# A change to a kernel

A Trainium2 kernel in raw Bass. Each change is traced through the code before it is run; then its result is given, and at the end why.

## The inputs

From the reference program:

~~~python
D_MODEL = 1024
BATCH = 1
SEQ = 1024
DEPTH = 2
ATTN_WIDTH = D_MODEL // 2
CONV_CHANNELS = D_MODEL - ATTN_WIDTH
V_HEAD_DIM = 64
N_HEADS = ATTN_WIDTH // V_HEAD_DIM
QK_NOPE_DIM = 64
QK_ROPE_DIM = 32
QK_HEAD_DIM = QK_NOPE_DIM + QK_ROPE_DIM
Q_LORA_RANK = 384
KV_LORA_RANK = 256
CONV_GROUPS = 8
CONV_KERNEL = 3
D_FF = 4 * D_MODEL
PLE_DIM = 256
ROPE_THETA = 10000.0
Q_BLOCK = 128
EPS = 1e-6
IN_SPLITS = (Q_LORA_RANK, KV_LORA_RANK, QK_ROPE_DIM, CONV_CHANNELS, CONV_CHANNELS, CONV_CHANNELS)
IN_WIDTH = sum(IN_SPLITS)
kernel_name = "hybrid_mla_shortconv_sandwich_encoder"
_drawn_inputs = setup_inputs
def setup_inputs(seed: int = 0) -> dict:
    key = jax.random.key(seed)
    ks = jax.random.split(key, 24)
    f32 = jnp.float32
    def w(k, shape, fan_in):
        return jax.random.normal(k, shape, f32) * (fan_in ** -0.5)
    def gain(k, dim):
        return 1.0 + 0.02 * jax.random.normal(k, (DEPTH, dim), f32)
    return {
        "x": jax.random.normal(ks[0], (BATCH, SEQ, D_MODEL), f32),
        "p": jax.random.normal(ks[1], (DEPTH, BATCH, SEQ, PLE_DIM), f32),
        "g_pre_mix": gain(ks[2], D_MODEL),
        "w_in": w(ks[3], (DEPTH, D_MODEL, IN_WIDTH), D_MODEL),
        "g_q_a": gain(ks[4], Q_LORA_RANK),
        "w_q_b": w(ks[5], (DEPTH, Q_LORA_RANK, N_HEADS * QK_HEAD_DIM), Q_LORA_RANK),
        "g_kv_a": gain(ks[6], KV_LORA_RANK),
        "w_kv_b": w(ks[7], (DEPTH, KV_LORA_RANK, N_HEADS * (QK_NOPE_DIM + V_HEAD_DIM)), KV_LORA_RANK),
        "w_conv": w(ks[8], (DEPTH, CONV_KERNEL, CONV_CHANNELS), CONV_KERNEL),
        "g_attn_out": gain(ks[9], ATTN_WIDTH),
        "g_conv_out": gain(ks[10], CONV_CHANNELS),
        "w_out": w(ks[11], (DEPTH, ATTN_WIDTH + CONV_CHANNELS, D_MODEL), ATTN_WIDTH + CONV_CHANNELS),
        "g_post_mix": gain(ks[12], D_MODEL),
        "g_pre_mlp": gain(ks[13], D_MODEL),
        "w_mlp_up": w(ks[14], (DEPTH, D_MODEL, D_FF), D_MODEL),
        "w_mlp_down": w(ks[15], (DEPTH, D_FF, D_MODEL), D_FF),
        "g_post_mlp": gain(ks[16], D_MODEL),
        "g_pre_ple": gain(ks[17], D_MODEL),
        "w_ple_gate": w(ks[18], (DEPTH, D_MODEL, D_MODEL), D_MODEL),
        "w_ple_proj": w(ks[19], (DEPTH, PLE_DIM, D_MODEL), PLE_DIM),
        "g_post_ple": gain(ks[20], D_MODEL),
    }
def setup_inputs(seed=0):
    import zlib
    import numpy as np
    out = dict(_drawn_inputs(seed))
    spreads = {}
    factors = {'g_q_a': 5.512,
     'g_kv_a': 3.125,
     'g_attn_out': 4.783,
     'g_conv_out': 5.129,
     'g_post_mix': 3.526,
     'g_pre_mlp': 3.687,
     'g_post_mlp': 4.165,
     'g_pre_ple': 8.0,
     'g_post_ple': 4.534}
    for name, (base, spread) in spreads.items():
        noise = np.random.default_rng([zlib.crc32(name.encode()), seed]).standard_normal(out[name].shape)
        drawn = base * np.exp(spread * noise) if base else spread * noise
        out[name] = __import__('jax').numpy.asarray(drawn.astype(out[name].dtype))
    for name, factor in factors.items():
        out[name] = (out[name] * factor).astype(out[name].dtype)
    return out
~~~

## The kernel

This version passes the check below. Parts that the changes do not touch are left out, as marked.

~~~python
import math
from contextlib import ExitStack
import concourse.bass as bass
import numpy as np
from concourse import mybir
DEPTH, SEQ, D = 2, 1024, 1024
P = 128
HALF = 512
DC = D // P
HEADS, NOPE, ROPE, V_DIM = 8, 64, 32, 64
QK = NOPE + ROPE
Q_RANK, KV_RANK = 384, 256
# ... lines 13 to 18 left out
SLOTS = 4
# ... lines 20 to 35 left out
STEPS = SEQ // P
# ... lines 37 to 81 left out
        for first, half in ((U_LEAD, 0), (D_LEAD, 2), (D_LAST, 2)):
# ... lines 83 to 107 left out
def uses_until(turn):
    return sum(u[0] <= turn for u in USED)
# ... lines 110 to 130 left out
def outputs_of(taker, n):
    return sum(taker_of(w) == taker for w, _ in IN_OUTS[:n])
# ... lines 133 to 150 left out
    return [(word.split(".")[0],) + tuple(int(n) for n in word.split(".")[1:]) for word in text.split()]
ATT_PE = steps("""
turn.0.0.0 turn.0.0.1 score.0.2 kv.1.0 score.0.3 turn.0.1.0 turn.0.1.1 pv.-1.3.0 kv.1.1 pv.-1.3.1 turn.0.2.0
turn.0.2.1 score.0.4 pv.0.0.0 turn.0.3.0 turn.0.3.1 score.0.5 pv.0.0.1 var.-1.1 v.1 turn.0.4.0 score.0.6 q.1.0
turn.0.4.1 score.0.7 pv.0.1.0 pv.0.1.1 turn.0.5.0 turn.0.5.1 mix.0.0 q.1.1 turn.0.6.0 turn.0.6.1 mix.0.1
score.1.0 pv.0.2.0 turn.0.7.0 turn.0.7.1 mix.1.0 var.0.0 pv.0.2.1 score.1.1
# ... lines 157 to 171 stand in the diff
copy_out.0 high.26 copy_out.1 square_out.0 copy_out.2 square_out.1 copy_out.3 high.27 square_out.2
square_out.3 copy_out.4 square_out.4 copy_out.5 square_out.5 copy_out.6 high.28 square_out.6 high.29
copy_out.7 square_out.7 copy_out.8 square_out.8 copy_out.9 square_out.9 high.30 post.0.0 copy_out.10
square_out.10 chunk.0.0.0 high.31 copy_out.11 chunk.0.0.1 square_out.11 high.32 copy_out.12 chunk.0.0.2
high.33 chunk.0.0.3 copy_out.13 high.34 chunk.0.0.4 copy_out.14 chunk.0.0.5 chunk.0.0.6 copy_out.15
chunk.0.0.7 high.35 pre_high.0.0 square_out.12 square_out.13 pre.0.0 square_out.14 high.36 hidden.0.0 square_out.15
high.37 post_high.0.1 hidden.0.1 high.38 post.0.1 hidden.1.0 chunk.0.1.0 high.39 hidden.1.1 chunk.0.1.1 chunk.0.1.2 copy.0
copy.1 copy.2 chunk.0.1.3 chunk.0.1.4 high.40 copy.3 copy.4 copy.5 chunk.0.1.5 chunk.0.1.6
chunk.0.1.7 copy.6 copy.7 high.41 pre.0.1
# ... lines 181 to 187 left out
rest.0.0 sum_out.15 value.0.1 low.37 post_low.0.1 rest.0.1 value.1.0 low.38 add_x.0.1.0 rest.1.0 add_x.0.1.1 value.1.1
chunk.0.1.0 low.39 rest.1.1 add_x.0.1.2 chunk.0.1.1 add_x.0.1.3 chunk.0.1.2 add_x.0.1.4 sum_chunk.0.1.1
# ... lines 190 to 194 left out
hidden.0.1 unit.2 hidden.0.7 square.1.1 hidden.0.4 hidden.0.5 hidden.0.6 square.1.0 hidden.0.2 unit.3 hidden.0.3
square.2.1 part.0 square.2.0 hidden.1.1 unit.4 hidden.1.7 square.3.1 hidden.1.4 hidden.1.5 hidden.1.6 part.1 part.2
part.3 part.4 part.5 part.6 square.3.0 hidden.1.2 hidden.1.3 square.4.1 square.4.0 part.7 part.8 part.9 part.10
part.11 part.12 part.13 part.14 part.15 part.16 part.17 part.18 part.19 part.20 part.21 part.22 part.23 part.24
part.25 part.26 part.27 unit.5
""")
BIG_DVE = steps("""
hidden.0.1 sum.0.7 unit.2 hidden.0.7 value.1.1 hidden.0.4 sum.0.5 sum.0.6 hidden.0.5 hidden.0.6 value.1.0 hidden.0.2
sum.0.3 unit.3 hidden.0.3 value.2.1 part.0 value.2.0 hidden.1.1 sum.1.7 unit.4 hidden.1.7 value.3.1 hidden.1.4 sum.1.5
sum.1.6 hidden.1.5 hidden.1.6 part.1 part.2 part.3 part.4 part.5 part.6 value.3.0 hidden.1.2 sum.1.3 hidden.1.3
value.4.1 value.4.0 part.7 use.0 part.8 use.1 part.9 use.2 part.10 use.3 part.11 part.12 use.4 part.13 use.5
part.14 use.6 part.15 part.16 use.7 part.17 use.8 part.18 use.9 part.19 part.20 use.10 part.21 use.11 part.22
use.12 part.23 part.24 use.13 part.25 part.26 use.14 part.27 use.15 use.16 unit.5 use.17 use.18 use.19
# ... lines 208 to 217 left out
high.98 hidden.30.0 high.99 post.1.0 hidden.30.1 chunk.1.0.0 chunk.1.0.1 high.100 high.101 hidden.31.0 chunk.1.0.2
chunk.1.0.3 high.102 high.103 hidden.31.1 chunk.1.0.4 chunk.1.0.5 square_down.1.0 high.104 chunk.1.0.6 square_down.1.1
high.105 chunk.1.0.7 square_down.1.2 embed.0 high.106 embed.1 square_down.1.3 embed.2 high.107 embed.3 square_down.1.4
square_down.1.5 embed.4 embed.5 square_down.1.6 square_down.1.7 embed.6 embed.7 high.108 embed.8 embed.9 embed.10
high.109 pre.1.0 embed.11 embed.12 embed.13 embed.14 high.110 embed.15 high.111 post.1.1 chunk.1.1.0 high.112
# ... lines 223 to 336 left out
for square in SQUARES:
# ... lines 338 to 352 left out
def encoder(nc, x_in, w_units, w_head, p_in, gains, table, consts, out):
# ... lines 354 to 359 left out
    def sem(name):
        return ctx.enter_context(nc.semaphore(name))
# ... lines 362 to 365 left out
    with ctx:
        den = sb("den", [P, 2, STEPS], f32)
# ... lines 368 to 374 left out
        wh = sb("wh", [P, SLOTS, 8, P], f32r)
# ... lines 376 to 378 left out
        wl = sb("wl", [P, SLOTS, 8, P], f32r)
# ... lines 380 to 387 left out
        sq = sb("sq", [P, 2, HALF], f32)
# ... lines 389 to 395 left out
        ones_r = sb("ones_r", [P, 4, P], f32r)
# ... lines 397 to 401 left out
        sb("rest", [P, 8], f32)
        ident, ones, blocks = cst[:, 0, :], ones_r[:, 0, :].bitcast(f32), ones_r[:, 1, :].bitcast(f32)
        HA, HB = 5, 7
        with ExitStack() as att:
# ... lines 406 to 425 left out
            of = sb("of", [P, HALF], f32, att)
            yh = sb("yh", [P, HALF], f32r, att)
            yl = sb("yl", [P, HALF], f32r, att)
# ... lines 429 to 443 left out
        ps = ctx.enter_context(nc.psum_tensor("ps", [P, 8, HALF], f32))
# ... lines 445 to 447 left out
        sums = dram("sums", [DEPTH * HEADS * 2, HALF], f32)
# ... lines 449 to 533 left out
        s_exp = sem("s_exp")
# ... lines 535 to 538 left out
        o_sq = sem("o_sq")
        o_copy = sem("o_copy")
        o_sum = sem("o_sum")
        den2_zero = sem("den2_zero")
        o_sq_hi = sem("o_sq_hi")
        o_sq_lo = sem("o_sq_lo")
        den_flat = sem("den_flat")
        den_sq = sem("den_sq")
# ... lines 547 to 552 stand in the diff
        o_y = sem("o_y")
        o_hi = sem("o_hi")
        o_lo = sem("o_lo")
        mix_in = sem("mix_in")
        mix_56 = sem("mix_56")
        mix_out = sem("mix_out")
        mix_copy = sem("mix_copy")
# ... lines 560 to 673 left out
        def head_unit(a, low):
            ring, held = ((wh, hh), (wl, hl))[low]
            return held[:, HB, 0:HEAD_UNIT].rearrange("p (k m) -> p k m", k=5) if a else ring[:, HEAD_SLOT, 0:5, :]
        def rows(a):
            return slice(a * V_DIM, (a + 1) * V_DIM)
        def high_at(h, a, t):
# ... lines 680 to 687 stand in the diff
            if L < 0 or (kind, k, t) not in TWO_PASSES or (L + 1 == DEPTH and k == 2):
                return 0
            return L * len(TWO_PASSES) + TWO_PASSES.index((kind, k, t)) + 1
        def raw_of(L, w):
            if w in BESIDE:
                i = BESIDE.index(w)
# ... lines 694 to 712 left out
        def half_of(ring, slot):
            return ring[:, slot, :, :].rearrange("p k m -> p (k m)").rearrange("p (k n) -> p k n", k=2)
        block = ctx.enter_context(nc.Block())
        @block.sync
        def _(sp):
# ... lines 718 to 748 left out
            def load_x(i):
                part = slice(2 * i, 2 * i + 2) if i < 4 else slice(4 * (i - 4), 4 * (i - 4) + 4)
                t = i // 4
                sp.dma_start(x[:, t, part, :], x_in[:, part, hs(t)]).then_inc(x_first[i], 16)
# ... lines 753 to 763 left out
            def store_x(L, t, i, pieces=2):
                n = DC // pieces
                part = slice(n * i, n * i + n)
# ... lines 767 to 770 left out
                sp.dma_start(out[:, part, hs(t)], x[:, t, part, :]).then_inc(x_stored[t], 16)
# ... lines 772 to 784 left out
            for L in range(DEPTH):
# ... lines 786 to 817 left out
                def store_attention(j, a, t):
                    sp.wait_ge(o_lo, L * 2 * HEADS + j * 4 + a * 2 + t + 2)
                    for src, dst in ((yh, mix_hi), (yl, mix_lo)):
                        sp.dma_start(dst[j, rows(a), hs(t)],
                                     src[rows(a), :].bitcast(f32)).then_inc(mix_stored, 16)
                def store_sums(h, t):
                    O = (L * HEADS + h) * 2 + t
                    sp.wait_ge(den_turn, O + 1)
                    for b in range(4):
                        sp.dma_start(sums[O].rearrange("(s b i) -> b s i", s=4, b=4)[b],
                                     dent[32 * b:32 * b + 4, t, :]).then_inc(den_out, 16)
# ... lines 829 to 837 stand in the diff
                load_head(2)
                for h in range(HEADS):
                    if 0 < h < HEADS - 1:
                        store_attention((h - 1) // 2, (h - 1) % 2, 0)
                    store_sums(h, 0)
                    load_sums(h, 0)
                    if h + 3 < HEADS:
# ... lines 845 to 885 left out
        def _(pe):
# ... lines 887 to 890 left out
            def unit_output(bank, slot, t, ready=None, order=range(DC)):
                for n, k in enumerate(order):
                    if ready is not None:
                        ready(k)
                    last = split_product(ps[:, bank, :], wh[:, slot, k, :], wl[:, slot, k, :],
                                         hh[:, k, hs(t)], hl[:, k, hs(t)], n == 0, n == DC - 1)
                return last
            def first_part(n, part):
                unit_ready(0, n)
                for k in part:
                    pe.wait_ge(pre_lo, pre_at(0, -1) * 16 + k + 1)
                    last = split_product(ps[:, n, :], wh[:, n, k, :], wl[:, n, k, :],
                                         hh[:, k, hs(0)], hl[:, k, hs(0)], k == 0, k == DC - 1)
                return last
            def kr_output(bank, slot, t):
                for k in range(DC):
                    nc.tensor.matmul(ps[:, bank, :], wl[:, slot, k, :], hh[:, k, hs(t)], start=k == 0, stop=False)
                    last = nc.tensor.matmul(ps[:, bank, :], wh[:, slot, k, :], hl[:, k, hs(t)], start=False, stop=k == DC - 1)
                return last
            def two_tiles(bank, slot, m, moving_hi, moving_lo, start=True, stop=True):
                for k in range(2):
                    tile = 2 * (m % 4) + k
                    last = split_product(ps[:, bank, :], wh[:, slot, tile, :], wl[:, slot, tile, :],
                                         moving_hi[:, k, :], moving_lo[:, k, :], start and k == 0, stop and k == 1)
                return last
            def two_passes(dst, ones, hi, lo):
                nc.tensor.matmul(dst, ones.bitcast(f32r), hi, start=True, stop=False)
                return nc.tensor.matmul(dst, ones.bitcast(f32r), lo, start=False, stop=True)
            def unit_ready(L, w):
                pe.wait_ge(w_lo, unit_split(L, w))
            def pre_stats(L, k, t):
# ... lines 922 to 925 left out
                if total:
                    pe.wait_ge(total_lo, total)
                    two_passes(ps[:, 7, :], ones_r[:, 0, :], rpre_r[:, t, :], sum_r[:, t, :]).then_inc(pre_stat, 1)
                else:
                    nc.tensor.matmul(ps[:, 7, :], ones, (xacc, tmp)[t][:, :], start=True, stop=True).then_inc(pre_stat, 1)
            def post_stats(L, k, t):
# ... lines 932 to 935 left out
                if total:
                    pe.wait_ge(total_lo, total)
                    two_passes(ps[:, 6, :], ones_r[:, 0, :], rpre_r[:, 1, :], accy_r[:, t, :]).then_inc(post_stat, 1)
# ... lines 939 to 948 left out
            for L in range(DEPTH):
                R = pre_at(L, -1)
                def conv_stat(j, t):
                    if j < TWO_PASS:
# ... lines 953 to 955 left out
                        two_passes(ps[:, 4 + t, :], ones_r[:, 1, :], cvr_r[:, t, :], cvs_r[:, t, :]).then_inc(cv_stat, 1)
# ... lines 957 to 961 left out
                def lora_stat(i):
# ... lines 963 to 965 left out
                    two_passes(ps[:, 6, :], ones_r[:, 0, :], sum_r[:, i % 2, :], accy_r[:, i % 2, :]).then_inc(lr_stat, 1)
# ... lines 967 to 1016 left out
                def keys_and_values(h, a, t, bank):
                    if t == 0:
                        pe.wait_ge(stage_lo, L * STAGES + h + 2)
                    for k in range(KVC):
                        last = split_product(ps[:, bank, :], head_unit(a, 0)[:, 3 + k, :], head_unit(a, 1)[:, 3 + k, :],
                                             hh[:, QC + k, hs(t)], hl[:, QC + k, hs(t)], k == 0, k == KVC - 1)
                    last.then_inc(kv_out, 1)
                def queries(h, a, t, bank):
                    for k in range(QC):
                        last = split_product(ps[:, bank, :], head_unit(a, 0)[:, k, :], head_unit(a, 1)[:, k, :],
                                             hh[:, k, hs(t)], hl[:, k, hs(t)], k == 0, k == QC - 1)
                    last.then_inc(q_out, 1)
                def values_by_token(h, a, t, bank):
                    pe.wait_ge(v_f, (L * HEADS + h) * 2 + 2)
                    for c in range(STEPS):
                        last = nc.tensor.transpose(ps[:, bank, c * V_DIM:(c + 1) * V_DIM],
                                                   accy[V_DIM:P, c // 4, (c % 4) * P:(c % 4 + 1) * P], cst[V_DIM:P, 0, V_DIM:P])
                    last.then_inc(v_out, 1)
                def scores(h, a, s):
# ... lines 1036 to 1047 left out
                    for kb in range(2):
                        last = split_product(ps[:, 2 * (s % 2) + kb, :], hh[:, HA + a, tok], hl[:, HA + a, tok],
                                             kh[:, a, hs(kb)], kl[:, a, hs(kb)], True, True)
                    last.then_inc(s_out, 1)
                def transposes(h, s, b):
# ... lines 1053 to 1060 left out
                    for c in range(4):
                        last = nc.tensor.transpose(ps[:, 4 + b, c * P:(c + 1) * P],
                                                   pr[:, s % 2, (4 * b + c) * P:(4 * b + c + 1) * P], ident)
                    last.then_inc(t_out, 1)
                def values(h, a, G, part):
                    H = L * HEADS + h
                    if part == 0:
                        pe.wait_ge(t_lo, 2 * step(L, h, 2 * G + 2))
                    if (h, G, part) == (0, 0, 0):
                        pe.wait_ge(v_zero, L + 1)
                    if (G, part) == (0, 0):
# ... lines 1072 to 1074 left out
                        else:
                            pe.wait_ge(o_ln, H * 2 - 1)
                    if (G, part) == (2, 0):
                        if h + 1 < HEADS:
                            pe.wait_ge(q_f, H * 2 + 4)
                        else:
                            pe.wait_ge(o_ln, H * 2)
                    dst = ps[:, 6 + G // 2, (G % 2) * 256:(G % 2 + 1) * 256]
                    for c in range(4 * part, 4 * part + 4):
                        nc.tensor.matmul(dst, vv[:, a, c, V_DIM:3 * V_DIM], pth[:, G % 2, c, :], start=c == 0, stop=False)
                        last = nc.tensor.matmul(dst, vv[:, a, c, 0:2 * V_DIM], ptl[:, G % 2, c, :], start=False, stop=c == 7)
                    if part == 1:
                        last.then_inc(pv_out, 1)
# ... lines 1088 to 1094 stand in the diff
                    for i, k in enumerate(order):
                        last = split_product(ps[:, n % 4, :], wh[:, slot, k, :], wl[:, slot, k, :],
                                             hh[:, k, hs(t)], hl[:, k, hs(t)], start and i == 0, stop and i == len(order) - 1)
                    return last
                def mix_first(n, piece):
                    if piece == 0:
# ... lines 1101 to 1106 left out
                def attend(h):
                    for kind, o, *n in head_steps(h, ATT_PE):
# ... lines 1109 to 1113 left out
                        elif kind == "kv":
                            if n[0] == 0:
                                if h:
                                    pe.wait_ge(o_ln, H * 2 - 1)
# ... lines 1118 to 1126 left out
                        elif kind == "q":
                            if n[0]:
                                pe.wait_ge(q_f, H * 2 + 3)
                            elif h:
                                pe.wait_ge(o_ln, H * 2)
# ... lines 1132 to 1175 left out
                def product(G, n):
# ... lines 1177 to 1194 left out
                    for c in range(2):
                        tile = 2 * (r % RING) + c
                        at = (2 + tile // 8, tile % 8)
                        last = split_product(ps[:, bank + n % 2, :], wh[:, at[0], at[1], :], wl[:, at[0], at[1], :],
                                             hidden_part(c, k, 0), hidden_part(c, k, 1), c == 0, c == 1)
                    last.then_inc(down_out, 1)
# ... lines 1201 to 1216 left out
                def two_groups(q, at, bank_free):
                    pe.wait_ge(up_lo, whole_at(L, q, 1))
                    for ms in MERGED:
                        for m in ms:
# ... lines 1221 to 1223 left out
                            last = two_tiles(4 + m - ms[0], slot_of(at[0] + m // 4), m, gh[:, :, hs(0)], gl[:, :, hs(0)], stop=False)
                        last.then_inc(half_out, 1)
                        for k in range(2):
                            if ms[0] == 0:
                                pe.wait_ge(up_lo, whole_at(L, q + 1, k))
                            for m in ms:
                                if m % 4 == 0 and k == 0:
                                    unit_ready(L, at[1] + m // 4)
                                last = one_tile(4 + m - ms[0], slot_of(at[1] + m // 4), m, k)
                                if k:
                                    last.then_inc(down_out, 1)
# ... lines 1235 to 1284 left out
                def embed(n):
# ... lines 1286 to 1290 left out
                    two_tiles(bank, slot_of(E_OF[m // 4]), m, half_of(wh, p_slot), half_of(wl, p_slot)).then_inc(e_out, 1)
# ... lines 1292 to 1322 left out
        def _(act):
# ... lines 1324 to 1327 left out
            def copy(dst, src, **more):
                return nc.scalar.activation(dst, src, ACT.Copy, **more)
            def split_unit(L, w):
# ... lines 1331 to 1340 left out
                if is_kr(w):
                    part = raw_of(L, w).rearrange("p (k m) -> p k m", k=DC)[:, :, NOPE:P]
                    copy(wl[:, slot_of(w), :, NOPE:P], part).then_inc(kr_both, 1)
                    copy(wh[:, slot_of(w), :, NOPE:P], part).then_inc(w_hi, 1)
                    return
                copy(wh[:, slot_of(w), :, :].rearrange("p k m -> p (k m)"), raw_of(L, w)).then_inc(w_hi, 1)
            def split_stage(L, k, dst):
                act.wait_ge(stage_in, (L * STAGES + k) * 16 + 16)
                copy(dst, stage[:, 0:dst.shape[1]]).then_inc(stage_hi, 1)
            taken = []
            def square(e, src):
# ... lines 1352 to 1360 left out
                nc.scalar.activation(dst, src, ACT.Square).then_inc(squared, 1)
            def split_head(L, h, a):
                split_stage(L, h, head_unit(a, 0).rearrange("p k m -> p (k m)"))
            def factor(dst, bank, width, stat, ln, r, count, bias=eps, part=slice(None)):
                act.wait_ge(stat, count)
                more = {} if bias is None else {"bias": bias[:, :]}
                nc.scalar.activation(dst, ps[part, bank, :], ACT.Ln, scale=1.0 / width, **more).then_inc(ln, 1)
                act.wait_ge(ln, count)
                nc.scalar.activation(dst, dst, ACT.Exp, scale=-0.5).then_inc(r, 1)
            def high_of_total(L, kind, k, t):
                group = (L + 1, "pre", -1, t) if (kind, k) == ("pre", 2) else (L, kind, k, t)
                act.wait_ge(*sum_at(last_of(*group)))
                copy(rpre_r[:, t if kind == "pre" else 1, :], sum_of(group + (0,))).then_inc(total_hi, 1)
# ... lines 1374 to 1377 left out
            def pre_chunk(L, k, t, c):
# ... lines 1379 to 1385 left out
                copy(hh[:, c, hs(t)], x[:, t, c, :], scale=gv[:, g_at + c:g_at + c + 1]).then_inc(pre_hi, 1)
# ... lines 1387 to 1390 left out
            def in_copy(L, n):
# ... lines 1392 to 1396 left out
                if kind == "C":
                    if j:
                        act.wait_ge(u_raw, L * 8 + 2 * (j - 1) + t + 1)
                    copy(cc[:, hs(t)], ps[:, IN_BANK[n], :]).then_inc(in_act, 1)
                else:
                    if j >= 2:
                        act.wait_ge(cv_raw, L * 4 + j - 1)
                    copy(bb[:, j % 2, hs(t)], ps[:, IN_BANK[n], :]).then_inc(in_act, 1)
            def conv_squares(L, j):
                for t in range(2):
                    act.wait_ge(cv_done, L * 6 + 2 * j + t + 1)
                    nc.scalar.activation(cvs[:, t, :], cv[:, hs(t)], ACT.Square).then_inc(cv_sq, 1)
# ... lines 1409 to 1418 left out
            for L in range(DEPTH):
                if L == 0:
                    factor(rpre[:, 0, :], 7, D, pre_stat, pre_ln, pre_r, 1)
                for n in range(8 if L else 0, len(IN_OUTS)):
# ... lines 1423 to 1432 left out
                    if kind == "kr":
                        act.wait_ge(in_out, L * 36 + n + 1)
                        copy(sq[NOPE:P, 1, :], ps[0:NOPE, IN_BANK[n], :]).then_inc(kr_copy, 1)
# ... lines 1436 to 1439 left out
                        for a in range(2):
                            copy(kh[NOPE:P, a, hs(t)], kr[NOPE:P, :]).then_inc(kr_hi, 1)
# ... lines 1442 to 1454 left out
                    for i in range(4):
                        if LSTAT_AT[i] - 1 == n:
# ... lines 1457 to 1459 left out
                            copy(sum_r[:, i % 2, :], accy[:, i % 2, :]).then_inc(lr_sum_hi, 1)
                    for j in range(CHUNKS - 1):
                        if MULT_AT[j] + 1 == n:
                            if kind != "kr":
                                conv_squares(L, j)
                            for t2 in range(2 if j < TWO_PASS else 0):
                                act.wait_ge(cv_sq, L * 8 + 2 * j + t2 + 1)
                                copy(cvr_r[:, t2, :], cvs[:, t2, :]).then_inc(cv_sq_hi, 1)
# ... lines 1468 to 1470 left out
                        if CY_AT[j] + 1 == n:
                            if j:
                                act.wait_ge(mix_stored, L * MIX_STORED + 32 * j)
                            for t2 in range(2):
                                act.wait_ge(cv_y, L * 8 + 2 * j + t2 + 1)
                                copy(cyh[:, hs(t2)], cv[:, hs(t2)]).then_inc(cv_hi, 1)
# ... lines 1477 to 1483 left out
                def latents(a, b):
                    for c, t in LATENTS[a:b]:
                        copy(hh[:, c, hs(t)], zr[:, c, hs(t)]).then_inc(lr_hi, 1)
                def values_by_channel(h, a, t, bank):
                    act.wait_ge(kv_out, (L * HEADS + h) * 2 + t + 1)
                    copy(accy[:, t, :], ps[:, bank, :]).then_inc(v_f, 1)
                def keys(h, a, t, bank):
                    act.wait_ge(kv_out, (L * HEADS + h) * 2 + t + 1)
                    copy(kh[0:NOPE, a, hs(t)], ps[0:NOPE, bank, :]).then_inc(k_hi, 1)
                def queries(h, a, t, bank):
                    act.wait_ge(q_f, (L * HEADS + h) * 2 + t + 1)
                    copy(hh[:, HA + a, hs(t)], (tmp, xacc)[t][:, :]).then_inc(q_hi, 1)
                def values_by_token(h, a, t, bank):
# ... lines 1497 to 1501 left out
                    copy(vv[:, a, :, V_DIM:2 * V_DIM],
                         ps[:, bank, :].rearrange("p (c d) -> p c d", c=STEPS)).then_inc(v_hi, 1)
                def exponentials(h, s):
# ... lines 1505 to 1508 left out
                    if s % 4 == 0 and (L or h >= 2):
                        act.wait_ge(den_sq, (L * HEADS + h - 2) * 2 + s // 4 + 1)
                    nc.scalar.activation(pr[:, s % 2, :], ps[:, 2 * (s % 2):2 * (s % 2) + 2, :].rearrange("p b n -> p (b n)"),
                                         ACT.Exp, bias=nm[:, s % 2:s % 2 + 1], scale=-1.0,
                                         accum_out=den[:, h % 2, s:s + 1]).then_inc(s_exp, 1)
                def high_of_transposed(h, s, b):
# ... lines 1515 to 1522 left out
                    copy(pth[:, G % 2, 4 * b:4 * b + 4, (s % 2) * P:(s % 2 + 1) * P],
                         ps[:, 4 + b, :].rearrange("p (c q) -> p c q", c=4)).then_inc(t_hi, 1)
                def outputs(h, a, t):
                    O = (L * HEADS + h) * 2 + t
                    act.wait_ge(pv_out, 2 * O + 2)
                    if t:
                        act.wait_ge(o_lo, O + 1)
                    elif O >= 2:
                        act.wait_ge(o_lo, O - 1)
                    copy(of[rows(a), :], ps[rows(1 - a), 6 + t, :]).then_inc(o_copy, 1)
# ... lines 1533 to 1548 stand in the diff
                    if O:
                        act.wait_ge(o_y, O)
                    nc.scalar.activation(sq[rows(a), 1, :], ps[rows(a), 6 + t, :], ACT.Ln, scale=1.0 / V_DIM).then_inc(o_ln, 1)
                def output_factor(h, a, t):
                    act.wait_ge(o_ln, (L * HEADS + h) * 2 + t + 1)
                    nc.scalar.activation(sq[rows(a), 1, :], sq[rows(a), 1, :], ACT.Exp, scale=-0.5).then_inc(o_r, 1)
                def high_of_output(h, a, t):
                    O = (L * HEADS + h) * 2 + t
                    act.wait_ge(o_y, O + 1)
                    if h < HEADS - 2:
                        act.wait_ge(mix_stored, L * MIX_STORED + 128 + (h * 2 + t) * 32)
                    copy(high_at(h, a, t), of[rows(a), :]).then_inc(o_hi, 1)
                def high_of_last_conv():
                    act.wait_ge(mix_stored, L * MIX_STORED + 96)
                    for t in range(2):
                        act.wait_ge(cv_y, L * 8 + 6 + t + 1)
                        copy(cyh[:, hs(t)], cv[:, hs(t)]).then_inc(cv_hi, 1)
                def attend(h):
                    for kind, o, *n in head_steps(h, ATT_ACT):
                        a = o % 2
                        if kind == "high":
                            high_of_transposed(o, *n)
                        elif kind == "exp":
# ... lines 1572 to 1584 left out
                        elif kind == "square":
                            output_squares(o, a, n[0])
                        elif kind == "sq_high":
                            high_of_squares(o, n[0])
                        elif kind == "ln":
# ... lines 1590 to 1594 left out
                        elif kind == "unit" and o + 2 < HEADS:
                            split_head(L, o + 2, a)
                        elif kind == "last":
# ... lines 1598 to 1607 left out
                for t in range(2):
                    nc.scalar.activation(cvs[:, t, :], cv[:, hs(t)], ACT.Square).then_inc(cv_sq, 1)
# ... lines 1610 to 1662 left out
                def mixed(n):
# ... lines 1664 to 1667 left out
                    copy(facc[:, t, m, :], ps[:, n % 4, :]).then_inc(mix_copy, 1)
# ... lines 1669 to 1672 left out
                def hidden_one(q, b, i):
# ... lines 1674 to 1676 left out
                    nc.scalar.activation(gh[:, i, hs(b)], stage[:, hs(1)], ACT.Square).then_inc(up_hi, 1)
                    nc.scalar.activation(stage[:, hs(0)], stage[:, hs(1)], ACT.Square).then_inc(up_sq, 1)
                def down_first(m):
                    act.wait_ge(down_out, L * DOWNS + m + 1)
                    copy(facc[:, 0, m, :], ps[:, 4 + m % 3, :]).then_inc(down_copy, 1)
# ... lines 1682 to 1691 left out
                def embedding(n):
                    t, c = EMBEDS[n]
                    act.wait_ge(e_out, L * 16 + n + 1)
                    copy(embedded(t, c), ps[:, PLE_OUTS.index(("e", n)) % 4, :]).then_inc(e_copy, 1)
# ... lines 1696 to 1703 left out
                def big_square(G, j, t):
                    act.wait_ge(up_v, up_at(L, G, j, t))
                    v = big_value_tile(j, t)
                    nc.scalar.activation(v, v, ACT.Square).then_inc(big_sq, 1)
                def big_hidden(G, c, k):
# ... lines 1709 to 1718 left out
                    copy(hidden_part(c, k, 0), big_value_tile(j, t)).then_inc(big_hi, 1)
                def big_part(G, n):
# ... lines 1721 to 1728 left out
                    copy(ring_part(wh, r % RING), part_source(L, G, n)).then_inc(part_hi, 1)
# ... lines 1730 to 1747 left out
            for c in range(len(TAIL_BANKS)):
                act.wait_ge(tail_sum, c + 1)
                copy(x[:, 1, c, :], ps[:, TAIL_BANKS[c], :]).then_inc(tail_copy, 1)
        @block.vector
        def _(dve):
            V = nc.vector
            def low(dst, whole, high):
                return V.tensor_tensor(dst, whole, high.bitcast(f32), ALU.subtract)
            def split_unit(L, w):
# ... lines 1757 to 1759 left out
                if is_kr(w):
                    part = raw_of(L, w).rearrange("p (k m) -> p k m", k=DC)[:, :, NOPE:P]
                    V.memset(wh[:, slot_of(w), :, 0:NOPE].bitcast(f32), 0.0).then_inc(kr_zero, 1)
                    low(wl[:, slot_of(w), :, 0:NOPE], part, wh[:, slot_of(w), :, NOPE:P]).then_inc(w_lo, 1)
                    return
                low(wl[:, slot_of(w), :, :].rearrange("p k m -> p (k m)"), raw_of(L, w),
                    wh[:, slot_of(w), :, :].rearrange("p k m -> p (k m)")).then_inc(w_lo, 1)
            def split_stage(L, k, dst, high):
                dve.wait_ge(stage_hi, L * STAGES + k + 1)
                low(dst, stage[:, 0:dst.shape[1]], high).then_inc(stage_lo, 1)
            def split_head(L, h, a):
                split_stage(L, h, head_unit(a, 1).rearrange("p k m -> p (k m)"), head_unit(a, 0).rearrange("p k m -> p (k m)"))
            def add_square(e):
# ... lines 1773 to 1780 left out
                V.tensor_tensor(acc, acc, sq[:, k % 2, :], ALU.add).then_inc(summed, 1)
# ... lines 1782 to 1787 left out
            def low_of_total(L, kind, k, t):
                dve.wait_ge(total_hi, total_at(L, kind, k, t))
                part = (sum_r if kind == "pre" else accy_r)[:, t, :]
                whole = (xacc, tmp)[t][:, :] if kind == "pre" else accy[:, t, :]
                low(part, whole, rpre_r[:, t if kind == "pre" else 1, :]).then_inc(total_lo, 1)
            def residual_chunk(L, k, t, c):
# ... lines 1794 to 1804 left out
                V.tensor_tensor(xc, xc, f, ALU.add).then_inc(x_new, 1)
# ... lines 1806 to 1835 left out
            V.tensor_scalar(ones_r[:, :, :].rearrange("p k m -> p (k m)"), stage[:, 0:4 * P], 0.0, None, ALU.is_gt).then_inc(stage_lo, 1)
            for L in range(DEPTH):
                def conv_taps(j):
# ... lines 1839 to 1843 left out
                    for i, k in ((1, 0), (2, 2)):
                        dve.wait_ge(tap, L * 12 + 3 * j + i)
                        V.scalar_tensor_tensor(cv[:, :], uu[:, k:SEQ + k], w[k], cv[:, :], ALU.mult, ALU.add).then_inc(tap, 1)
# ... lines 1847 to 1868 left out
                for n in range(8 if L else 0, len(IN_OUTS)):
# ... lines 1870 to 1894 left out
                    if kind == "kr":
# ... lines 1896 to 1900 left out
                        V.tensor_tensor(sq[both, 1, :], sq[both, 1, :], ps[both, IN_BANK[n], :], ALU.add).then_inc(kr_whole, 1)
                        dve.wait_ge(kr_whole, L * 2 + t + 1)
                        V.tensor_tensor(sq[one, 0, :], sq[QK:P, 1, :], tab[QK:P, hs(t)], ALU.mult)
                        V.tensor_tensor(kr[one, :], sq[one, 1, :], tab[one, hs(t)], ALU.mult).then_inc(kr_cos, 1)
                        dve.wait_ge(kr_cos, L * 2 + t + 1)
                        V.tensor_tensor(kr[QK:P, :], kr[one, :], sq[one, 0, :], ALU.add).then_inc(kr_sum, 1)
                        dve.wait_ge(kr_sum, L * 2 + t + 1)
                        V.tensor_tensor(kr[one, :], kr[one, :], sq[one, 0, :], ALU.add).then_inc(in_dve, 1)
# ... lines 1909 to 1958 left out
                def values_by_token(h, a, t, bank):
                    dve.wait_ge(v_hi, L * HEADS + h + 1)
                    low(vv[:, a, :, 2 * V_DIM:3 * V_DIM], ps[:, bank, :].rearrange("p (c d) -> p c d", c=STEPS),
                        vv[:, a, :, V_DIM:2 * V_DIM]).then_inc(v_lo, 1)
# ... lines 1963 to 1973 left out
                def turned_sums(h, t):
                    O = (L * HEADS + h) * 2 + t
                    dve.wait_ge(den_sq, O + 1)
                    if O >= 2:
                        dve.wait_ge(den_out, 64 * O - 64)
                    V.transpose(dent[:, t, :], den2[:, t, :]).then_inc(den_flat, 1)
                    dve.wait_ge(den_flat, O + 1)
                    V.tensor_scalar(dent[:, t, :], dent[:, t, :], V_DIM * EPS, None, ALU.mult).then_inc(den_turn, 1)
                def output_sum(h, a, t):
                    dve.wait_ge(o_copy, (L * HEADS + h) * 2 + t + 1)
# ... lines 1984 to 1991 stand in the diff
                                           sq[rows(a), 1, :], ALU.mult, ALU.mult).then_inc(o_y, 1)
                def low_of_output(h, a, t):
                    dve.wait_ge(o_hi, (L * HEADS + h) * 2 + t + 1)
                    low(low_at(h, a, t), of[rows(a), :], high_at(h, a, t)).then_inc(o_lo, 1)
                def attend(h):
                    for kind, o, *n in head_steps(h, ATT_DVE):
# ... lines 1998 to 2000 left out
                        elif kind == "least":
# ... lines 2002 to 2010 left out
                        elif kind == "q_low":
                            low_of_queries(o, a, n[0])
                        elif kind == "den":
                            turned_sums(o, n[0])
                        elif kind == "sum":
                            output_sum(o, a, n[0])
                        elif kind == "sq_low":
# ... lines 2018 to 2022 left out
                        elif kind == "unit" and o + 2 < HEADS:
                            split_head(L, o + 2, a)
                        elif kind == "last":
# ... lines 2026 to 2082 left out
                def add_one(m):
# ... lines 2084 to 2087 left out
                    V.tensor_tensor(f, f, ps[:, 4 + m % 3, :], ALU.add).then_inc(down_add, 1)
# ... lines 2089 to 2094 left out
                def big_sum_of(G, c, k):
# ... lines 2096 to 2100 left out
                    elif k == 5:
                        dve.wait_ge(big_sq, squared_at(L, G, 2 * c + 1, 1))
                        V.tensor_tensor(y, y, w, ALU.add).then_inc(big_sum, 1)
# ... lines 2104 to 2113 left out
                def big_part(G, n):
                    r = (made_at(0, G, n) - 1) % RING
                    dve.wait_ge(part_hi, made_at(L, G, n))
                    low(ring_part(wl, r), part_source(L, G, n), ring_part(wh, r)).then_inc(part_lo, 1)
                def big_use(G, u):
# ... lines 2119 to 2125 left out
                    V.tensor_tensor(f, f, ps[:, bank:bank + 2, :], ALU.add if sign > 0 else ALU.subtract).then_inc(down_add, 1)
                def whole(n):
# ... lines 2128 to 2130 left out
                    V.tensor_tensor(f, f, facc[:, 1, m + QUARTERS:m + QUARTERS + 2, :], ALU.add).then_inc(down_whole, 1)
# ... lines 2132 to 2169 left out
        def _(pool):
            def add_square(e):
# ... lines 2172 to 2179 left out
                nc.gpsimd.tensor_tensor(acc, acc, sq[:, k % 2, :], ALU.add).then_inc(lr_summed, 1)
# ... lines 2181 to 2183 left out
            for L in range(DEPTH):
# ... lines 2185 to 2203 left out
                            pool.wait_ge(cv_raw, L * 4 + j + 1)
                            for t2 in range(2):
                                nc.gpsimd.tensor_tensor(cv[:, hs(t2)], cv[:, hs(t2)], rpre[:, t2, :], ALU.mult).then_inc(cv_done, 1)
                    for e in squares_of_in(L, n):
                        if e[1] == "lora":
                            add_square(e)
# ... lines 2210 to 2215 stand in the diff
                        pool.wait_ge(s_exp, step(L, h, 4 * t + 3) + 1)
                        if O >= 2:
# ... lines 2218 to 2223 stand in the diff
                def part_sums(G, i, k):
                    w = QUARTER_LOADS[G][i]
                    b11, b12, b21, b22 = (raw[:, w % RAW, 2 * P * at:2 * P * (at + 1)] for at in range(4))
                    t1 = spare[i % 2][:, :]
                    if k == 5:
                        pool.wait_ge(w_in[w % RAW], loaded_at(L, w))
# ... lines 2230 to 2249 left out
def kernel(**inputs):
# ... lines 2251 to 2253 left out
    def tiles(w, rows, cols):
        return np.stack([w[:, r:r + P][:, :, cols] for r in rows], axis=2)
# ... lines 2256 to 2325 left out
~~~

## The check

Each version is built for the chip and then run in the instruction-level simulator with its race detector on. The run must end, and the outputs must be finite and agree with the reference within bounds. A version can fail by a data race, a semaphore race, a deadlock, NaN or inf, wrong values, a read of memory that it has not written, or a refusal by the build. The simulator fills memory that was never written with NaN and refuses most reads of bytes that still belong to an earlier tile.

## Change 1, to the kernel above

~~~diff
--- before.py
+++ after.py
@@ -157,15 +157,15 @@
 """)
 ATT_ACT = steps("""
 high.0.0.0 high.0.0.1 exp.0.1 y.-1.0 v.1.0 k.1.0 last.7.1 exp.0.2 high.0.1.0 high.0.1.1 exp.0.3 v.1.1 k.1.1
-out.-1.1 high.0.2.0 high.0.2.1 square.-1.1 sq_high.-1.1 unit.0 last.6.0 high.0.3.0 high.0.3.1 exp.0.4 ln.-1.1
+out.-1.1 high.0.2.0 high.0.2.1 square.-1.1 unit.0 last.6.0 high.0.3.0 sq_high.-1.1 high.0.3.1 exp.0.4 ln.-1.1
 last.7.2 exp.0.5 v_turned.1 high.0.4.0 high.0.4.1 r.-1.1 q.1.0 exp.0.6 y.-1.1 high.0.5.0 high.0.5.1 exp.0.7
-out.0.0 high.0.6.0 high.0.6.1 square.0.0 last.7.3 sq_high.0.0 q.1.1 high.0.7.0 high.0.7.1 exp.1.0 ln.0.0 r.0.0
+out.0.0 high.0.6.0 high.0.6.1 square.0.0 last.7.3 q.1.1 sq_high.0.0 high.0.7.0 high.0.7.1 exp.1.0 ln.0.0 r.0.0
 """)
 ATT_DVE = steps("""
 scale.-1.0 low.0.0.0 low.0.0.1 least.0.2 k.1.0 last.7.1 least.0.3 low.0.1.0 low.0.1.1 y.-1.0 k.1.1 sum.-1.1
-low.0.2.0 low.0.2.1 sq_low.-1.1 least.0.4 low.0.3.0 low.0.3.1 den.0.0 least.0.5 unit.0 last.6.0 last.7.2
+low.0.2.0 low.0.2.1 least.0.4 low.0.3.0 sq_low.-1.1 low.0.3.1 den.0.0 least.0.5 unit.0 last.6.0 last.7.2
 v_turned.1 least.0.6 q.1.0 low.0.4.0 low.0.4.1 scale.-1.1 least.0.7 q_low.1.0 low.0.5.0 low.0.5.1 q.1.1
-sum.0.0 low.0.6.0 low.0.6.1 den.0.1 last.7.3 sq_low.0.0 least.1.0 q_low.1.1 low.0.7.0 low.0.7.1 y.-1.1
+sum.0.0 low.0.6.0 low.0.6.1 den.0.1 last.7.3 least.1.0 q_low.1.1 sq_low.0.0 low.0.7.0 low.0.7.1 y.-1.1
 least.1.1
 """)
 MIX_ACT = steps("""
@@ -547,6 +547,7 @@
         den_turn = sem("den_turn")
         den_out = sem("den_out")
         den_in = sem("den_in")
+        den_add = sem("den_add")
         o_var = sem("o_var")
         o_ln = sem("o_ln")
         o_r = sem("o_r")
@@ -680,8 +681,12 @@
             return yh[rows(a), :] if h < HEADS - 2 else hh[rows(a), PAIRS - 1, hs(t)]
         def low_at(h, a, t):
             return yl[rows(a), :] if h < HEADS - 2 else hl[rows(a), PAIRS - 1, hs(t)]
-        def square_parts(h):
-            return (wh[:, 1, 0:4, :], wl[:, 1, 0:4, :]) if h < HEADS - 1 else (yh[:, :], yl[:, :])
+        def square_part(h, low):
+            part = rows(h % 2 if low else 1 - h % 2)
+            return half_of(wh, 1)[part, 0, :] if h < HEADS - 1 else yh[part, :]
+        def sum_row(h, i):
+            first = V_DIM * (1 - h % 2)
+            return sq[first:first + 1, i, :]
         def is_kr(w):
             return w < O_AT and kind_of(w)[0] == "kr"
         def total_at(L, kind, k, t):
@@ -829,9 +834,11 @@
                 def load_sums(h, t):
                     O = (L * HEADS + h) * 2 + t
                     sp.wait_ge(den_out, 64 * O + 64)
-                    if O:
-                        sp.wait_ge(o_ln, O)
-                    sp.dma_start(sq[rows(1 - h % 2), 0, :], sums[O:O + 1].partition_broadcast(V_DIM)).then_inc(den_in, 16)
+                    if t:
+                        sp.wait_ge(den_add, O)
+                    elif O:
+                        sp.wait_ge(o_y, O)
+                    sp.dma_start(sum_row(h, 1), sums[O:O + 1]).then_inc(den_in, 16)
                 def load_mix(c, done):
                     sp.dma_start(hh[:, c, :].bitcast(f32), mix_hi[c]).then_inc(done, 16)
                     sp.dma_start(hl[:, c, :].bitcast(f32), mix_lo[c]).then_inc(done, 16)
@@ -1088,7 +1095,8 @@
                 def variances(h, a, t):
                     O = (L * HEADS + h) * 2 + t
                     pe.wait_ge(o_sq_lo, O + 1)
-                    two_passes(ps[:, 6 + t, :], ones_r[:, 2 + a, :], *square_parts(h)).then_inc(o_var, 1)
+                    parts = half_of(wh, 1)[:, 0, :] if h < HEADS - 1 else yh[:, :]
+                    nc.tensor.matmul(ps[:, 6 + t, :], ones_r[:, 0, :], parts, start=True, stop=True).then_inc(o_var, 1)
                 def mix_part(n, order, start, stop):
                     m, t = OUT_OUTS[n]
                     slot = slot_of(OUT_UNIT[n])
@@ -1533,16 +1541,16 @@
                 def output_squares(h, a, t):
                     O = (L * HEADS + h) * 2 + t
                     act.wait_ge(o_sum, O + 1)
-                    nc.scalar.activation(sq[rows(a), 0, :], of[rows(a), :], ACT.Square).then_inc(o_sq, 1)
+                    nc.scalar.activation(sq[rows(1 - a), 0, :], of[rows(a), :], ACT.Square).then_inc(o_sq, 1)
                 def high_of_squares(h, t):
                     O = (L * HEADS + h) * 2 + t
                     act.wait_ge(o_sq, O + 1)
-                    act.wait_ge(den_in, 16 * O + 16)
+                    act.wait_ge(den_add, O + 1)
                     if (h, t) == (0, 0):
                         act.wait_ge(in_out, (L + 1) * len(IN_OUTS))
                     if (h, t) == (HEADS - 1, 0):
                         act.wait_ge(mix_stored, (L + 1) * MIX_STORED)
-                    copy(square_parts(h)[0], sq[:, 0, :]).then_inc(o_sq_hi, 1)
+                    copy(square_part(h, 0), sq[rows(1 - h % 2), 0, :]).then_inc(o_sq_hi, 1)
                 def output_ln(h, a, t):
                     O = (L * HEADS + h) * 2 + t
                     act.wait_ge(o_var, O + 1)
@@ -1984,8 +1992,7 @@
                     V.tensor_tensor(of[rows(a), :], of[rows(a), :], ps[rows(a), 6 + t, :], ALU.add).then_inc(o_sum, 1)
                 def low_of_squares(h, t):
                     dve.wait_ge(o_sq_hi, (L * HEADS + h) * 2 + t + 1)
-                    high, rest = square_parts(h)
-                    low(rest, sq[:, 0, :], high).then_inc(o_sq_lo, 1)
+                    low(square_part(h, 1), sq[rows(1 - h % 2), 0, :], square_part(h, 0)).then_inc(o_sq_lo, 1)
                 def output(h, a, t, j):
                     dve.wait_ge(o_r, (L * HEADS + h) * 2 + t + 1)
                     V.scalar_tensor_tensor(of[rows(a), :], of[rows(a), :], gatt[rows(a), j:j + 1],
@@ -2210,6 +2217,11 @@
                 pool.wait_ge(lr_lo, L * 10 + 10)
                 nc.gpsimd.tensor_tensor(carry[:, :], eps[:, :], eps[:, :], ALU.add)
                 nc.gpsimd.memset(vv[:, :, :, 0:V_DIM].bitcast(f32), 0.0).then_inc(v_zero, 1)
+                def add_sums(h, t):
+                    O = (L * HEADS + h) * 2 + t
+                    pool.wait_ge(den_in, 16 * O + 16)
+                    pool.wait_ge(o_sq, O + 1)
+                    nc.gpsimd.tensor_tensor(sum_row(h, 0), sum_row(h, 0), sum_row(h, 1), ALU.add).then_inc(den_add, 1)
                 for h in range(HEADS):
                     for t in range(2):
                         O = (L * HEADS + h) * 2 + t
@@ -2218,6 +2230,9 @@
                             pool.wait_ge(den_turn, O - 1)
                         part = den[:, h % 2, 4 * t:4 * t + 4]
                         nc.gpsimd.tensor_tensor(den2[:, t, 0:4], part, part, ALU.mult).then_inc(den_sq, 1)
+                        if h or t:
+                            add_sums(*((h, 0) if t else (h - 1, 1)))
+                add_sums(HEADS - 1, 1)
                 pool.wait_ge(x_new, post_at(L, 0) * 16 + 16)
                 nc.gpsimd.tensor_tensor(carry[:, :], eps[:, :], eps[:, :], ALU.add)
                 nc.gpsimd.memset(facc[:, 1, :, :], 0.0).then_inc(f_zero, 1)
~~~

### Trace

1. Hunks in order.
- ATT_ACT, ATT_DVE: `sq_high.-1.1`, `sq_high.0.0`, `sq_low.-1.1`, `sq_low.0.0` move later.
- New semaphore `den_add`.
- `square_parts` becomes `square_part(h, low)`, a 64-partition slice of `half_of(wh, 1)[:, 0, :]` or `yh`; `sum_row(h, i)` is one partition of `sq[:, i, :]`, at 64 for even h, 0 for odd h.
- `load_sums`: one row into `sum_row(h, 1)`; the `o_ln` wait becomes `den_add` (t=1) or `o_y` (t=0).
- `variances`: one matmul with `ones_r[:, 0, :]` into bank 6+t.
- `output_squares` writes `sq[rows(1 - a), 0, :]`.
- `high_of_squares` waits `den_add`, copies 64 partitions.
- `low_of_squares` writes `square_part(h, 1)`.
- Pool: `add_sums`, called one output late, plus a final call.

2. Values. For h=0: the squares land in `sq[64:128, 0]`, Pool adds the scaled denominator row into partition 64, the high part goes to `wh[64:128]`, the low part to `wh[0:64]`. The all-ones matmul sums 128 partitions: high plus low of squares plus one denominator row, already multiplied by `V_DIM * EPS` in `turned_sums`. `output_ln` scales by `1.0 / V_DIM`, giving mean square plus EPS·den². The contents of `ones_r[:, 0]` are left out; it serves as the full-width ones in `pre_stats`. All 128 partitions of `parts` are written by the two splits before `pe.wait_ge(o_sq_lo, O + 1)` passes.

3. Operand legality. `low(...)` reads `sq[rows(1 - h % 2), 0, :]` and `square_part(h, 0)`, both starting at the same partition (64 for h=0), so the start-partition rule of the Trainium skill, "VectorE: DVE Perf Modes", which concerns SBUF inputs, is met; only the output sits in the other half. ScalarE already shifts halves in `copy(of[rows(a), :], ps[rows(1 - a), ...])`. Pool's operands are both one partition of SBUF at 0 or 64. `half_of(wh, 1)[part, 0, :]` is [64, 512], matching `HALF`.

4. Counts. `den_add` rises once per output in the order O=0 (after `den_sq` of O=1), O=1 (after `den_sq` of O=2), and finally O=15 per layer; 16 per layer, so `den_add >= O + 1` names output O. `den_in` rises 16 per load. Load O=1 waits `den_add >= 1`, which follows load 0; load O=2 waits `o_y >= 2`, which follows output 1. No two loads are in flight on `den_in`.

5. Can Pool's order deadlock? `add_sums(h, 0)` follows `den_sq` of (h,1), which needs `exp.0.7`; in ATT_ACT `exp.0.7`, `square.0.0`, `sq_high.0.0` come in that order. `add_sums(h-1, 1)` follows `den_sq` of (h,0), which needs `exp.0.3`; order is `exp.0.3`, `square.-1.1`, `sq_high.-1.1`. On DVE `den.0.0` waits `den_sq` only, which Pool issues before blocking in `add_sums(h-1, 1)`. `den.0.1` needs `den_sq` (h,1), behind `add_sums(h-1, 1)`, which needs load (h-1,1). On SP that load follows `store_sums(h-1, 1)` (needs `den.0.1` of h-1) and waits `den_add` for (h-1,0). Load (h,0) waits `o_y` for (h-1,1): `scale.-1.1` of head h, after `den.0.0`, before `den.0.1`. The tail of the SP loop is left out. Among printed waits no cycle forms.

6. PE against the later `sq_low`. `var.-1.1` follows `score.0.5` and `pv.0.0.1`; `sq_low.-1.1` now precedes `low.0.3.1`, and needs `sq_high.-1.1`, placed after `high.0.3.0`, which needs `turn.0.3.0`, before `var.-1.1` on PE. `pv.0.0.1` needs lows of steps 0 and 1 only. `var.0.0` follows `turn.0.7.1`; `turn.0.7.b` needs the step-6 banks freed, and `sq_high.0.0`, `sq_low.0.0` precede the step-7 copies. `q_low.1.1` needs ACT `q.1.1`, now before `sq_high.0.0`. These orders are consistent.

7. The DMA write into `sq[., 1]`, t=1. Load (0,1), O=1, writes `sq[64, 1]`. The previous reader is `add_sums(0, 0)`, closed by `sp.wait_ge(den_add, O)`. Head 0's `output_ln` uses `sq[0:64, 1]`, disjoint. For even h above 0, the earlier user of `sq[64:128, 1]` is head h-1, finished under the `o_y` wait of load (h,0).

8. Same, t=0. Load (1,0), O=2, writes `sq[0, 1]`, inside `sq[rows(0), 1]`, which head 0's ln, factor and `output` use. `o_y >= 2` counts outputs (0,0) and (0,1) complete. Closed. For O=16, row 64 is in head 7's half; `o_y >= 16` covers it, and layer 1's earlier uses of `sq` precede the `den_turn` wait in `store_sums`.

9. Next writer of the loaded row. Head 1's `output_ln` (1,0), O=2, writes `sq[64:128, 1]`, where `add_sums(0, 1)` read row 64. It waits `o_var >= 3`, behind `o_sq_lo >= 3`, `o_sq_hi >= 3`, `den_add >= 3`. The semaphore chain orders it.

10. `sq[., 0]` rewrites. Square (h,1) rewrites `sq[rows(1-a), 0]`, last read by `low_of_squares(h, 0)` and written by Pool. It waits `o_sum >= O + 1`; `output_sum` is on DVE after `sq_low.0.0` but waits `o_copy`, and `outputs` for t=1 waits `o_lo >= O + 1`. With O=1 that is 2: `store_attention` shows the offset (`j * 4 + a * 2 + t + 2` for output (h,t)), so one extra increment exists per count base and `o_lo >= 2` is `low_of_output(0, 0)`, downstream of `o_sq_lo` for (0,0). Closed. Square (1,0) writes `sq[0:64, 0]`, last used by head -1 terms; far earlier, covered via `o_lo >= O - 1` and its chain.

11. `wh` slot 1 halves. `high_of_squares(h, 1)` writes the half read by `variances(h, 0)`; `o_sq` follows `o_lo` for (h,0), which follows `o_var`. For (1,0), O=2: the high part goes to `wh[0:64]`, read by `variances(0, 1)` and written by `low_of_squares(0, 1)`. The new wait `den_add >= 3` follows load (1,0), which waits `o_y >= 2`, behind `o_r`, `o_ln`, `o_var >= 2`. The chain is at least as strong as the removed `o_ln` wait.

12. `yh` for h=7: both halves are written; `mix_stored` guards (7,0), and `high_at` for h≥6 goes to `hh`. (7,1) is ordered as in step 11.

13. Pool neighbours. `add_sums` touches partitions 0 or 64 of `sq`; the neighbouring `den2` multiply touches `den` and `den2` only. Consecutive `add_sums` on one row, (h,0) and (h,1), are ordered through load (h,1)'s `den_add` wait, which satisfies the warning in the Trainium skill, "GPSIMD Engine Reference", that successive Pool instructions need a semaphore. Later users of `sq[., 0]` in the mix phase have their waits left out; the final add precedes `o_sq_hi` and everything downstream.

14. No fault is established. The riskiest new access is the DMA into `sum_row(h, 1)` for t=0, which lands in the half the previous head's Ln, Exp and scale use; `sp.wait_ge(o_y, O)` closes it. A residual risk is a cycle through the unprinted end of the SP head loop. The version is expected to pass.

Verdict before the run: it passes the check (chance of passing: 72 in 100).

### Result

The version failed with a data race.

~~~text
RaceCondition: Serialization hazard (Pool instruction with Q7 core 4 reading SBUF partitions 64-79 then Pool instruction with Q7 core 0 reading SBUF partitions 64-79): the earlier instruction is Pool instruction #40 and engine Pool is only synchronized with Pool instructions through #39 when the current instruction issues; two Q7 cores both reading, or both writing, the same 16 SBUF partitions at the same time can corrupt data and hang the Pool engine (seen on trn2 hardware). Make the Pool engine wait for the earlier instruction's completion before it issues the current one.
Earlier instruction:
I-28157 :  PL TensorTensor wait:S[s_exp]>=8 out=[dt.float32@den2_set+32:[[64, 128], [1, 4]]] in=[dt.float32@den_set+4:[[16, 128], [1, 4]], dt.float32@den_set+4:[[16, 128], [1, 4]]] op=AluOpType.mult  update:S[den_sq]++1
Current instruction:
I-28160 :  PL TensorTensor wait:S[o_sq]>=1 out=[dt.float32@sq_set+65536:[[1024, 1], [1, 512]]] in=[dt.float32@sq_set+65536:[[1024, 1], [1, 512]], dt.float32@sq_set+66048:[[1024, 1], [1, 512]]] op=AluOpType.add  update:S[den_add]++1
~~~

## Trying a fix

The message names Pool instruction #40, the `den2` multiply of head 0, t=1 (`s_exp` >= 8), and the `add_sums(0, 0)` behind it. Pool is synchronized only through #39. Cores count from the operand's start partition: the multiply starts at 0, so core 4 takes partitions 64-79, while `sum_row(0, i)` starts at 64, so core 0 takes that row. Neither `den_in` nor `o_sq` covers the multiply, so the added call `if h or t: add_sums(...)` sets off the overlap. The reverse order has the same slip: after an even head's add, the next multiply uses core 4 again without a wait. Pool has to wait for `den_sq` before each add in the loop and for `den_add` before each multiply. The two final adds use partition 0, core 0 throughout. Moving the row would break the half layout.

~~~diff
--- before.py
+++ after.py
@@ -2229,7 +2229,9 @@
                         if O >= 2:
                             pool.wait_ge(den_turn, O - 1)
+                            pool.wait_ge(den_add, O - 1)
                         part = den[:, h % 2, 4 * t:4 * t + 4]
                         nc.gpsimd.tensor_tensor(den2[:, t, 0:4], part, part, ALU.mult).then_inc(den_sq, 1)
                         if h or t:
+                            pool.wait_ge(den_sq, O + 1)
                             add_sums(*((h, 0) if t else (h - 1, 1)))
                 add_sums(HEADS - 1, 1)
~~~

`den_sq` >= O + 1 counts the multiply just issued, and `den_add` >= O - 1 counts the add of output O - 2, the last one issued in the loop. At O = 16 it leaves out the last add of layer 0, which sits on partition 0 with core 0. Both waits name work already ahead in Pool's own queue, so they add no cycle. The remaining risk is a second fault in the moved DMA, the `sq` halves or left-out lines. Chance of passing: 80 in 100.

The patched version passed the check.

The run confirms that the two waits clear the reported race; the patched version was not run on a chip. The `den_sq` wait cures the fault and keeps the change. No run tested either wait alone. "before each add in the loop" says too much: an odd head's add starts at partition 0, so core 0 serves that row in both instructions.

"The reverse order has the same slip" is false, and the `den_add` wait before the multiply is redundant. The multiply of output O already waits for `s_exp`, which counts `exp.0.3` or `exp.0.7` of its head. In `ATT_ACT` the first of these follows `sq_high.0.0` of the head before, and the second follows `sq_high.-1.1` of the same pass. Each of those two steps waits for `den_add` to reach O - 1 before its copy, so the add of output O - 2 is complete when the multiply starts.

## Why change 1 failed

The deciding rule comes from the message: two Q7 cores may not both read, or both write, the same 16 partitions at once, and here the tensors even differ. It reports corruption and hangs on trn2. The Trainium skill, "GPSIMD Engine Reference", agrees that consecutive Pool instructions overlap across cores. Before the change, the multiply had no one-row neighbour among the printed lines.

The trace in hindsight. Step 13 reached the pair and dismissed it: "the neighbouring `den2` multiply touches `den` and `den2` only". It took different tensors to make adjacent Pool instructions independent, and compared bytes, not partition ranges. It then spent the cited warning on two `add_sums` calls, which are neighbours only for h = 7; for every other head a multiply stands between (h,0) and (h,1). It also overstated that warning, which covers reading what another core wrote, not every successive pair.

Step 3 noted "one partition of SBUF at 0 or 64" without asking which core serves it.

Step 5's claim that `den.0.0` "waits `den_sq` only" is false: `turned_sums` also waits `den_out` once O >= 2, though this played no part in the failure. Step 10's "head -1 terms" do not exist in layer 0, where its `o_lo >= O - 1` is 1 for O=2 and, by that step's own offset, names no output. Step 14's "No fault is established" inherited step 13.

To carry over. When a change adds a Pool instruction whose partition range starts elsewhere than its Pool neighbours' (one row at partition 64 beside a 128-partition op), see whether the two both read, or both write, some group of 16 partitions with different cores. If they do, each must be ordered after the completion of the one before it, even where the tensors differ. The order may come from a direct wait or from a chain of waits through another engine.
